# A change to a kernel

A Trainium2 kernel in raw Bass. Each change is traced through the code before it is run; then its result is given, and at the end why.

## The inputs

From the reference program:

~~~python
D_MODEL = 1024
BATCH = 1
SEQ = 512
DEPTH = 2
GRID_W = 64
CTX_LEN = 256
N_EVEN = (DEPTH + 1) // 2
N_ODD = DEPTH // 2
EPS = 1e-6
ML_HEADS = 4
ML_DK = 64
ML_DV = 128
ML_CHUNK = 64
SC_WIDTH = D_MODEL // 2
CONV_K = 3
HYB_SIZES = (ML_HEADS * ML_DK, ML_HEADS * ML_DK, ML_HEADS * ML_DV, ML_HEADS * ML_DV, 4 * ML_HEADS, SC_WIDTH, SC_WIDTH, SC_WIDTH)
HYB_IN = sum(HYB_SIZES)
HYB_OUT = ML_HEADS * ML_DV + SC_WIDTH
ATT_HEADS = 16
KV_HEADS = 4
HEAD_DIM = 64
ATT_IN = (ATT_HEADS + 2 * KV_HEADS) * HEAD_DIM
Q_BLOCK = 128
ROPE_THETA = 10000.0
MLP_HIDDEN = 4 * D_MODEL
MEM_LEN = 256
ROPE_THETA_2 = 500000.0
MLA_HEADS = 8
MLA_NOPE = 64
MLA_ROPE = 32
MLA_V = 64
MLA_Q_LORA = 384
MLA_KV_LORA = 256
DIFF_HEADS = 8
DIFF_D = 64
DIFF_ROT = DIFF_D // 4
MEM_HEADS = 4
MEM_HD = 128
N_BRANCH = 3
D_FF = 4 * D_MODEL
DEEPNORM_ALPHA = (2 * DEPTH) ** 0.25
DEEPNORM_BETA = (8 * DEPTH) ** -0.25
LN_EPS = 1e-5
MLA_OUT = MLA_HEADS * MLA_V
DIFF_QK = DIFF_HEADS * 2 * DIFF_D
def setup_inputs(seed=0):
    out = dict(first_inputs(seed))
    for name, value in second_inputs(seed + 1).items():
        if name != "x":
            out[name + "_2"] = value
    return out
def setup_inputs(seed=0):
    import zlib
    import numpy as np
    out = dict(_drawn_inputs(seed))
    spreads = {}
    factors = {'mlstm_norm_g': 5.931,
     'q_norm_g': 8.0,
     'k_norm_g': 8.0,
     'b_gate_2': 8.0,
     'mla_q_norm_2': 8.0,
     'mla_kv_norm_2': 8.0,
     'mla_w_uq_2': 3.527,
     'diff_lambda_2': 5.394,
     'diff_subln_2': 8.0}
    for name, (base, spread) in spreads.items():
        noise = np.random.default_rng([zlib.crc32(name.encode()), seed]).standard_normal(out[name].shape)
        drawn = base * np.exp(spread * noise) if base else spread * noise
        out[name] = __import__('jax').numpy.asarray(drawn.astype(out[name].dtype))
    for name, factor in factors.items():
        out[name] = (out[name] * factor).astype(out[name].dtype)
    return out
~~~

## The kernel

This version passes the check below. Parts that the changes do not touch are left out, as marked.

~~~python
from contextlib import ExitStack, contextmanager
import concourse.bass as bass
from concourse import mybir
F32, F32R, I32 = mybir.dt.float32, mybir.dt.float32r, mybir.dt.int32
ACT, ALU, AXX, AXXY = mybir.ActivationFunctionType, mybir.AluOpType, mybir.AxisListType.X, mybir.AxisListType.XY
P = 128
D, KT = 1024, 8
CTX, SEQ = 256, 512
TOK = CTX + SEQ
HALF = TOK // 2
X0 = CTX
EPS, LN_EPS = 1e-6, 1e-5
ML_HEADS, ML_DV = 4, 128
ALPHA = (2 * 2) ** 0.25
# ... lines 15 to 20 left out
X_SEGS = ((X0, SEQ),)
# ... lines 22 to 26 left out
    def next(self, n=1):
        self.k += n
        return self.base + self.k
# ... lines 30 to 32 left out
class DiffCounts:
    def __init__(self):
        self.scored, self.exps_done, self.maxima_ready, self.combined = Count(), Count(), Count(), Count()
        self.high_done, self.low_ready, self.raw_done, self.turned_ready = Count(), Count(), Count(), Count()
        self.operands_ready, self.values_ready = Count(), Count()
        self.output_done, self.roots_done, self.diag_ready, self.scaled = Count(), Count(), Count(), Count()
    def per_layer(self, engine):
        if engine == "pe":
            return [(self.exps_done, 52), (self.combined, 80), (self.low_ready, 20), (self.raw_done, 46),
# ... lines 42 to 48 stand in the diff
        self.done, self.entered, self.free = done, entered, free
        self.at, self.count, self.uses = 0, Count(), [Count() for _ in range(4)]
    def reserve(self):
        b = self.at % 4
# ... lines 53 to 93 left out
def build(nc, a, out, n_blocks, extra):
    with ExitStack() as ctx:
# ... lines 96 to 99 left out
        psum = ctx.enter_context(nc.psum_tensor("psum", [P, 8, 512], F32))
        X = sb("X", [P, KT, TOK])
        Hh, Hl = sb("Hh", [P, KT, TOK], F32R), sb("Hl", [P, KT, TOK], F32R)
        Gh, Gl = sb("Gh", [P, KT, TOK], F32R), sb("Gl", [P, KT, TOK], F32R)
        raw = sb("raw", [P, 2, WORDS])
        Wh, Wl = sb("Wh", [P, 2, WORDS], F32R), sb("Wl", [P, 2, WORDS], F32R)
        M = sb("M", [P, 4096])
# ... lines 107 to 119 left out
        lvec = sb("lvec", [P, NLVEC])
        mod = sb("mod", [P, 12, KT, 2])
# ... lines 122 to 133 left out
        tile_done = sem("tile_done")
        bank_free = [sem(f"bank_free{b}") for b in range(4)]
        acc_done, acc_free = sem("acc_done"), sem("acc_free")
        handed, hand_free = sem("handed"), sem("hand_free")
        v_chain, a_chain = sem("v_chain"), sem("a_chain")
        for_pe, for_act = sem("for_pe"), sem("for_act")
# ... lines 140 to 146 left out
        scored, exps_done, maxima_ready, combined = sem("scored"), sem("exps_done"), sem("maxima_ready"), sem("combined")
        high_done, low_ready, raw_done, turned_ready = sem("high_done"), sem("low_ready"), sem("raw_done"), sem("turned_ready")
# ... lines 149 to 157 left out
        def _(sp):
# ... lines 159 to 163 left out
            for n in range(ADA_FIRST):
# ... lines 165 to 167 left out
                sp.dma_start(M[:, s * WORDS:(s + 1) * WORDS], a["ada"][n, :, :]).then_inc(ada_landed[s], 16)
# ... lines 169 to 171 left out
            sp.dma_start(M[:, 3072:3328], a["masks"]).then_inc(masks_loaded, 16)
# ... lines 173 to 193 left out
        def _(pool):
            pool.sem_inc(w_low, 2)
            with pool.Fori(0, n_blocks // 2) as i:
                for s in range(2):
                    pool.wait_ge(w_high, 2 * i + s + 1)
                    for q in range(4):
                        c = slice(q * WORDS // 4, (q + 1) * WORDS // 4)
                        last = pool.tensor_tensor(Wl[:, s, c], raw[:, s, c], Wh[:, s, c].bitcast(F32), ALU.subtract)
                    last.then_inc(w_low, 1)
# ... lines 203 to 214 left out
NVEC, NLVEC = VEC[None], LVEC[None]
def parts_of(t0, n):
    for p0, pn, c in PARTS:
        lo, hi = max(t0, p0), min(t0 + n, p0 + pn)
# ... lines 219 to 229 left out
def hybrid_scratch(v):
    M = v["M"]
    return [M[:, i * TOK:(i + 1) * TOK] for i in (1, 2, 3)] + [M[:, 3328:4096]]
def gate_rows(v, d):
    M = v["M"]
    return M[32 * d:32 * d + 4, 0:TOK], M[64 + 32 * d:68 + 32 * d, 0:TOK]
def latent_scratch(v):
    M = v["M"]
    kv, kv_sq, q_sq = ([M[:, t * SEQ:(t + 1) * SEQ] for t in ts] for ts in ((0, 1), (2, 3), (4, 5, 6)))
    return kv, kv_sq, q_sq, M[:, 7 * SEQ:8 * SEQ], v["sc"][:, 48:52], v["sc"][:, 52:56]
def layer_norm_scratch(v):
    M, sc = v["M"], v["sc"]
    scaled = [M[:, i * SEQ:(i + 1) * SEQ] for i in range(4)]
    diags = [M[:, i * SEQ:(i + 1) * SEQ] for i in range(4, 7)]
    return scaled, diags, [sc[:, at:at + 4] for at in (32, 36, 40, 56)], sc[:, 0:8]
def norm_scratch(v, at):
    M = v["M"]
    return [M[:, at + TOK * i:at + TOK * (i + 1)] for i in range(3)], M[:, at + 3 * TOK:at + 4 * TOK]
DIFF_TILES = 6 + 8 * 13 - 2 - 2 + 2
MLA_TILES = 3 + 8 * 9 - 1 - 3 + 1
MEM_TILES = 3 * 7 + 3
# ... lines 251 to 256 stand in the diff
TWO_PI_PARTS = (6.28125, 0.0019350051879882812, 3.019916050561733e-07)
PI_BELOW = 3.1415925
ROUND = 1.5 * 2 ** 23
def act_program(nc, block, v, n_blocks, extra):
    X, M, hand, raw, Wh, psum, vec, lvec, sc, tab = (v[n] for n in ("X", "M", "hand", "raw", "Wh", "psum", "vec", "lvec", "sc", "tab"))
    S0, S1, D32 = v["S0"], v["S1"], v["D32"]
    handed, hand_free, a_chain, for_act = v["handed"], v["hand_free"], v["a_chain"], v["for_act"]
    @block.scalar
    def _(act):
        tiles = Tiles(v["tile_done"], v["loops_entered"])
        blocks, landed = [0], [Count(), Count()]
        slots, given, wants, own = [0], Count(), Count(), Count()
        p_slot, pv = [0], Count()
        def next_weights():
# ... lines 271 to 273 left out
            act.activation(Wh[:, s], raw[:, s], ACT.Copy).then_inc(v["w_high"], 1)
        def give(src, func, n, p=slice(0, P), pieces=None, **kw):
# ... lines 276 to 280 left out
            for cols, one, k in pieces:
                last = act.activation(hand[p, s, cols], one, func, **k)
            last.then_inc(handed, 1)
        def from_bank(b, n, func, p=slice(0, P), **kw):
            give(psum[p, b, 0:n], func, n, p, **kw)
        def loop(trips, n_tiles, n_blocks, n_hand, n_wants, n_pv=0, more=()):
            assert n_blocks % 2 == 0 and n_hand % 2 == 0
            counts = [(landed[0], 8 * n_blocks), (landed[1], 8 * n_blocks), (given, n_hand), (wants, n_wants), (pv, n_pv)]
            return repeat(act, trips, tiles, n_tiles, counts + list(more))
# ... lines 290 to 304 left out
        def updated_squares(k, segs):
            act.wait_ge(for_act, wants.next())
# ... lines 307 to 317 left out
        def shifted_layer_norm(bcol, residual):
            scaled, _, (_, _, variance, _), residual_b = layer_norm_scratch(v)
            tiles.skip(1)
            act.wait_ge(for_act, wants.next())
            give(variance, ACT.Sqrt, 4, bias=sc[:, 61:62])
            for k in range(KT):
                act.wait_ge(for_act, wants.next())
                bias = v["lvec"][:, bcol + k:bcol + k + 1]
                act.activation(v["Hh"][:, k, X0:TOK], scaled[k % 4], ACT.Identity, bias=bias).then_inc(handed, 1)
                if residual:
                    last = act.activation(X[:, k, X0:TOK], scaled[k % 4], ACT.Identity, scale=ALPHA, bias=residual_b[:, k:k + 1])
                else:
                    last = act.activation(X[:, k, X0:TOK], scaled[k % 4], ACT.Identity, bias=bias)
                last.then_inc(v["x_final"], 1)
        def shifted_rms(segs, layer, which, at=1024):
            shift = 0 if which == 0 else 3
            from_bank(tiles.look(act), sum(n for _, n in segs) // P, ACT.Sqrt, scale=1.0 / D, bias=sc[:, 60:61])
            scaled, _ = norm_scratch(v, at)
            for k in range(KT):
                act.wait_ge(for_act, wants.next())
                for lo, hi, c in SPANS[2 - len(segs):]:
                    last = act.activation(v["Hh"][:, k, lo:hi], scaled[k % 3][:, lo:hi],
                                          ACT.Identity, bias=v["mod"][:, 6 * layer + shift, k, c:c + 1])
                last.then_inc(handed, 1)
# ... lines 342 to 347 left out
        def mlp(segs, squared=False, centred=False):
# ... lines 349 to 375 left out
        for d in range(2):
            act.wait_ge(for_act, wants.next())
# ... lines 378 to 381 left out
            act.wait_ge(for_act, wants.next())
# ... lines 383 to 386 left out
        def projected(h, i):
# ... lines 388 to 391 left out
            if kind != 2:
                kept = (gate_raw, cu, None, last_raw)[kind]
                act.activation(kept[:, c], psum[:, b, 0:HALF], ACT.Copy).then_inc(v["bank_free"][b], 1)
# ... lines 395 to 398 left out
        for h in range(ML_HEADS):
# ... lines 400 to 402 left out
            for group, n in ((0, CTX), (1, SEQ)):
                tiles.skip(2)
                for step, (kt, dirs) in enumerate(ML_KEYS[group]):
                    act.wait_ge(for_act, wants.next())
                    for d in dirs:
                        lo, hi, dg = ml_range(group, kt, d)
# ... lines 409 to 423 left out
                act.wait_ge(for_act, wants.next())
# ... lines 425 to 434 left out
        for m in range(KT):
            used(2)
            if m == 0:
                act.dma_start(M[:, 0:1024], v["a"]["axial"]).then_inc(v["layer_loaded"], 16)
# ... lines 439 to 442 left out
        diff_counts = DiffCounts()
        attention_act(act, v, tiles, next_weights, diff_counts)
        act.wait_ge(for_act, wants.next())
        act.dma_start(M[:, 0:512].bitcast(I32), v["a"]["pos"]).then_inc(v["layer_loaded"], 16)
        for m in range(KT):
            used()
            updated_squares(m, X_SEGS)
            if m in SINE_TILES:
                t = SINE_TILES.index(m) ^ 1
                act.wait_ge(for_act, wants.next())
                act.activation(tab[:, t * SEQ:(t + 1) * SEQ], v["stage"][:, t // 2, 0:SEQ], ACT.Sin).then_inc(v["sines"], 1)
        shifted_rms(X_SEGS, 1, 1)
        act.wait_ge(for_act, wants.next())
        act.dma_start(M[:, 0:2048].rearrange("p (k t) -> p k t", t=CTX),
                      v["a"]["memT"].rearrange("(k p) t -> p k t", p=P)).then_inc(v["layer_loaded"], 16)
# ... lines 458 to 464 stand in the diff
                       next_weights, diff_counts)
        last_weights()
def second_act(act, v, tiles, used, used_centred, give, from_bank, loop, l, mlp, shifted_layer_norm, wants,
               next_weights, diff_counts):
    lvec, sc, psum = v["lvec"], v["sc"], v["psum"]
    def gate_from(b, i, m):
        at = LVEC["b_gate"] + i * KT + m
# ... lines 472 to 479 stand in the diff
            if paired:
                used(2)
            else:
# ... lines 483 to 505 left out
    latent_queries(2)
    latent_act(act, v, tiles, from_bank, next_weights, gate_from, gate, diff_counts)
    branch(0, True, True)
    diff_act(act, v, tiles, next_weights, gate_from, diff_counts)
# ... lines 510 to 515 stand in the diff
    mlp(X_SEGS, centred=True)
    shifted_layer_norm(LVEC["ln2_b"], False)
    act.wait_ge(v["x_final"], 2 * KT + 2 * KT * l)
def attention_views(v):
# ... lines 520 to 522 left out
    M = v["M"]
    q_raw, q_sq = ([M[:, (t + j) * SEQ:(t + j + 1) * SEQ] for j in range(2)] for t in (2, 4))
# ... lines 525 to 531 left out
def attention_act(act, v, tiles, next_weights, counts):
    psum, vec = v["psum"], v["vec"]
    Gh, Ph, Kh, Qh, Vh = (v[n] for n in ("Gh", "Ph", "Kh", "Qh", "Vh"))
    exp, k32, k2, q_raw, q_sq, v_raw, neg, bias, total, roots, root_q = attention_views(v)
    def exps(g, u):
        t, qt = u // 4, u % 4
        for a in range(2):
            act.wait_ge(v["maxima_ready"], counts.maxima_ready.next())
            e = exp[u % 2][:, TOK * a:TOK * (a + 1)].rearrange("p (c k) -> p c k", c=2)
            act.activation(e, psum[:, 4 + 2 * a:6 + 2 * a, 0:HALF], ACT.Exp, scale=root_q[g % 2][t][:, 2 * qt + a:2 * qt + a + 1],
                           bias=bias[:, a:a + 1], accum_out=total[:, a:a + 1]).then_inc(v["exps_done"], 1)
    def high_weights(u):
        for i in range(3):
            b = tiles.look(act)
            act.activation(key_rows(Gh, Ph, i, u % 4), psum[:, b, :].rearrange("p (k q) -> p k q", q=P),
                           ACT.Copy).then_inc(v["high_done"], 1)
    def high_output(g, t, half):
        b = tiles.look(act)
        mine, q = slice(64 * (g % 2), 64 * (g % 2) + 64), slice(X0 + 256 * half, X0 + 256 * half + 256)
        for a in range(2):
            act.activation(Gh[64 * a:64 * a + 64, 2 * g + t, q], psum[mine, b, 256 * a:256 * a + 256],
                           ACT.Copy).then_inc(v["high_done"], 1)
    def keys():
        for j in range(2):
# ... lines 556 to 558 left out
            act.activation(k2[:, c], psum[:, b, 0:HALF], ACT.Square).then_inc(v["raw_done"], 1)
        next_weights()
    def queries(t):
        b = tiles.look(act)
        act.activation(q_raw[t], psum[:, b, :], ACT.Copy, scale=vec[:, VEC["qg"]:VEC["qg"] + 1])
        act.activation(q_sq[t], psum[:, b, :], ACT.Square).then_inc(v["raw_done"], 1)
        next_weights()
    def values():
        for j in range(2):
            b = tiles.look(act)
            act.activation(v_raw[:, j * HALF:(j + 1) * HALF], psum[:, b, 0:HALF], ACT.Copy).then_inc(v["raw_done"], 1)
# ... lines 570 to 573 left out
    def high_keys():
        act.activation(Kh[:], k32, ACT.Copy).then_inc(v["high_done"], 1)
    def high_queries(t):
        act.activation(Qh[:], q_raw[t], ACT.Copy).then_inc(v["high_done"], 1)
    def high_values():
        for c, n in ((0, 4), (4, 2)):
            b = tiles.look(act)
            act.activation(Vh[:, c:c + n, :], psum[:, b, 0:n * P].rearrange("p (k d) -> p k d", d=P), ACT.Copy).then_inc(v["high_done"], 1)
# ... lines 582 to 634 left out
    psum, X, stage, soft, S0 = (v[n] for n in ("psum", "X", "stage", "soft", "S0"))
    root_q = latent_scratch(v)[4]
    Hh, Gh, Kh, Qh, Vh = (v[n] for n in ("Hh", "Gh", "Kh", "Qh", "Vh"))
# ... lines 638 to 684 left out
        more, before = h < 7, h > 0
# ... lines 686 to 711 left out
    psum, X, stage, soft, S0, S1 = (v[n] for n in ("psum", "X", "stage", "soft", "S0", "S1"))
    Hh, Gh, Kh, Qh, Vh = (v[n] for n in ("Hh", "Gh", "Kh", "Qh", "Vh"))
# ... lines 714 to 737 left out
        act.activation(X[:, tile, 0:CTX], psum[:, b, 0:CTX], ACT.Copy).then_inc(v["raw_done"], 1)
# ... lines 739 to 753 left out
        more, before = h < 7, h > 0
# ... lines 755 to 798 left out
    psum, X, stage, soft, sc = (v[n] for n in ("psum", "X", "stage", "soft", "sc"))
    Hh, Gh, Kh, Qh, Vh = (v[n] for n in ("Hh", "Gh", "Kh", "Qh", "Vh"))
# ... lines 801 to 848 left out
def pe_program(nc, block, v, n_blocks):
    Hh, Hl, Gh, Gl, Wh, Wl = (v[n] for n in ("Hh", "Hl", "Gh", "Gl", "Wh", "Wl"))
    Ph, Pl, Qh, Ql, Kh, Kl, Vh, Vl = (v[n] for n in ("Ph", "Pl", "Qh", "Ql", "Kh", "Kl", "Vh", "Vl"))
    psum, S0, S1, M, tab, diag, onesr = (v[n] for n in ("psum", "S0", "S1", "M", "tab", "diag", "onesr"))
    ones, bones, ident, rot0, rot1, rot2 = (v[n] for n in ("ones", "bones", "ident", "rot0", "rot1", "rot2"))
    @block.tensor
    def _(pe):
        tiles = Tiles(v["tile_done"], v["loops_entered"], v["bank_free"])
# ... lines 857 to 863 left out
        def loop(trips, n_tiles, n_blocks, n_ready, n_acc=0, more=()):
            return repeat(pe, trips, tiles, n_tiles, [(low, n_blocks), (ready, n_ready), (acc, n_acc)] + list(more))
# ... lines 866 to 871 left out
        def project(w, cols, act, t0, n, per_k=None, ks=range(KT), m=P):
            b = tiles.take(pe)
            for k in ks:
                if per_k:
                    wait_ready(per_k)
                mm = mm3(psum[0:m, b, 0:n], (w[0][:, k, cols], w[1][:, k, cols]),
                         (act[0][:, k, t0:t0 + n], act[1][:, k, t0:t0 + n]), k == ks[0], k == ks[-1])
            mm.then_inc(v["tile_done"], 1)
        def project_tokens(w, cols, act_tile, token_tiles, ks=range(KT)):
# ... lines 881 to 886 left out
            mm.then_inc(v["tile_done"], 1)
# ... lines 888 to 896 left out
                            mm.then_inc(v["tile_done"], 1)
        def exact(dst_rows, n, lhsT, rhs):
            b = tiles.take(pe)
            pe.matmul(psum[0:dst_rows, b, 0:n], lhsT, rhs, start=True, stop=True).then_inc(v["tile_done"], 1)
        H, G = (Hh, Hl), (Gh, Gl)
# ... lines 902 to 911 left out
                column_sums(tiles.take(pe), 0, S0).then_inc(v["tile_done"], 1)
# ... lines 913 to 919 left out
            column_sums(b, 4, S1).then_inc(v["tile_done"], 1)
# ... lines 921 to 923 left out
        def rms_stats(segs, at=1024):
# ... lines 925 to 931 left out
            mm.then_inc(v["tile_done"], 1)
# ... lines 933 to 936 left out
        def back(segs, beside=None):
# ... lines 938 to 943 left out
        def mlp(segs, beside=None):
# ... lines 945 to 984 left out
                    mm.then_inc(v["tile_done"], 1)
# ... lines 986 to 992 left out
            mm.then_inc(v["tile_done"], 1)
# ... lines 994 to 1010 left out
            mm.then_inc(v["tile_done"], 1)
        pe.wait_ge(v["rows_done"], 2)
        point, weighed = 0, Count(2 + ML_GIVEN)
        for h in range(ML_HEADS):
# ... lines 1015 to 1035 left out
            for group, g0, n in ((0, 0, CTX), (1, X0, SEQ)):
# ... lines 1037 to 1041 left out
                def values(kt, d, count):
# ... lines 1043 to 1048 left out
                    lo, hi, _ = ml_range(group, kt, d)
                    c, first, last = slice(lo, hi), d not in started, count
# ... lines 1051 to 1053 left out
                    pe.matmul(psum[:, 6 + j, c], onesr[:], Pl[:, s, c], start=False, stop=last).then_inc(v["acc_done"], 1)
# ... lines 1055 to 1060 left out
                            True, True).then_inc(v["tile_done"], 1)
# ... lines 1062 to 1078 left out
        for ks in ((0, 1, 2, 4, 5, 6), (7,), (3,)):
# ... lines 1080 to 1085 left out
                    mm.then_inc(v["tile_done"], 1)
# ... lines 1087 to 1093 left out
        diff_counts = DiffCounts()
# ... lines 1095 to 1101 left out
        with loop(2, SECOND_TILES, 162, SECOND_READY, 0, diff_counts.per_layer("pe")):
# ... lines 1103 to 1105 left out
                column_sums(tiles.take(pe), 0, squares).then_inc(v["tile_done"], 1)
# ... lines 1107 to 1121 left out
            cq = [tuple(g[:, 4 + t, X0:TOK] for g in G) for t in range(3)]
            latent_pe(pe, v, tiles, weights, project, mm3, exact, cq, n_block, lambda: square_sums(q_sq[0]), diff_counts)
            tools = tiles, weights, project, wait_ready, mm3, psum, v["tile_done"]
            branch(pe, tools, H, G, True, lambda: None)
            last_spread = diff_pe(pe, v, tiles, weights, project, mm3, exact, diff_counts)
            branch(pe, tools, H, G, False, last_spread)
            memory_pe(pe, v, tiles, weights, project, mm3, diff_counts)
# ... lines 1129 to 1135 stand in the diff
            layer_stats()
def attention_pe(pe, v, tiles, weights, project, project_first, mm3, exact, counts):
    psum, hand, ident, ones, bones, rot0 = (v[n] for n in ("psum", "hand", "ident", "ones", "bones", "rot0"))
    H, G, Ph, Pl = (v["Hh"], v["Hl"]), (v["Gh"], v["Gl"]), v["Ph"], v["Pl"]
# ... lines 1140 to 1142 left out
    def scores(g, u):
        q = slice(u % 4 * P, (u % 4 + 1) * P)
        if g or u:
            pe.wait_ge(v["exps_done"], counts.exps_done.next(2))
        if u % 4 == 0:
            pe.wait_ge(v["operands_ready"], counts.operands_ready.next())
        for c in range(2):
            k = slice(c * HALF, (c + 1) * HALF)
            for i, (x, y) in enumerate(((Qh, Kh), (Qh, Kl), (Ql, Kh))):
                for a in range(2):
                    rows = slice(64 * a, 64 * a + 64)
                    mm = pe.matmul(psum[:, 4 + 2 * a + c, 0:HALF], x[rows, q], y[rows, k], start=i == 0, stop=i == 2)
                    if i == 2:
                        mm.then_inc(v["scored"], 1)
# ... lines 1157 to 1165 left out
            mm.then_inc(v["tile_done"], 1)
# ... lines 1167 to 1176 left out
        mm.then_inc(v["tile_done"], 1)
    def keys():
        w = weights()
        for t0, n in ALL_SEGS:
# ... lines 1181 to 1183 left out
    def square_sums(t):
        b = tiles.take(pe)
        pe.wait_ge(v["raw_done"], counts.raw_done.next(3 if t == 0 else 1))
# ... lines 1187 to 1194 left out
        mm.then_inc(v["tile_done"], 1)
# ... lines 1196 to 1205 left out
    def turned_values():
        pe.wait_ge(v["raw_done"], counts.raw_done.next(2))
# ... lines 1208 to 1211 left out
            mm.then_inc(v["tile_done"], 1)
# ... lines 1213 to 1258 left out
    psum, X, stage, S0, ident, rot1 = (v[n] for n in ("psum", "X", "stage", "S0", "ident", "rot1"))
    Hh, Hl, Qh, Ql, Kh, Kl, Vh, Vl = (v[n] for n in ("Hh", "Hl", "Qh", "Ql", "Kh", "Kl", "Vh", "Vl"))
# ... lines 1261 to 1275 left out
        mm.then_inc(v["tile_done"], 1)
# ... lines 1277 to 1285 left out
        mm.then_inc(v["tile_done"], 1)
    def turned_values(head):
        b = tiles.take(pe)
        for tt in range(4):
            mm = pe.transpose(psum[:, b, tt * P:(tt + 1) * P], X[:, 4 + 2 * (head % 2) + tt // 2, tt % 2 * P:(tt % 2 + 1) * P], ident)
        mm.then_inc(v["tile_done"], 1)
# ... lines 1292 to 1298 left out
            mm.then_inc(v["tile_done"], 1)
# ... lines 1300 to 1306 left out
        mm.then_inc(v["tile_done"], 1)
# ... lines 1308 to 1317 left out
        more, before = h < 7, h > 0
# ... lines 1319 to 1343 left out
    psum, X, stage, S1, diag = (v[n] for n in ("psum", "X", "stage", "S1", "diag"))
    Hh, Hl, Qh, Ql, Kh, Kl, Vh, Vl = (v[n] for n in ("Hh", "Hl", "Qh", "Ql", "Kh", "Kl", "Vh", "Vl"))
# ... lines 1346 to 1360 left out
        mm.then_inc(v["tile_done"], 1)
# ... lines 1362 to 1367 left out
        for tt in range(4):
            mm = pe.transpose(psum[:, b, tt * P:(tt + 1) * P], X[:, 6 + tt // 2, tt % 2 * P:(tt % 2 + 1) * P], ident)
        mm.then_inc(v["tile_done"], 1)
# ... lines 1371 to 1377 left out
        mm.then_inc(v["tile_done"], 1)
# ... lines 1379 to 1383 left out
        mm.then_inc(v["tile_done"], 1)
# ... lines 1385 to 1398 left out
        mm.then_inc(v["tile_done"], 1)
# ... lines 1400 to 1404 left out
        for tt in range(2):
            mm = pe.transpose(psum[:, b, tt * P:(tt + 1) * P], X[:, 6, tt * P:(tt + 1) * P], ident)
        mm.then_inc(v["tile_done"], 1)
# ... lines 1408 to 1411 left out
            pe.matmul(psum[:, b, :], ones, diag[:].rearrange("p b q -> p (b q)"), start=True, stop=True).then_inc(v["tile_done"], 1)
        return issue
    for h in range(8):
        more, before = h < 7, h > 0
# ... lines 1416 to 1444 left out
def memory_pe(pe, v, tiles, weights, project, mm3, counts):
    psum, X, stage, ident = (v[n] for n in ("psum", "X", "stage", "ident"))
    H, G = (v["Hh"], v["Hl"]), (v["Gh"], v["Gl"])
# ... lines 1448 to 1464 left out
            mm.then_inc(v["tile_done"], 1)
# ... lines 1466 to 1473 left out
        mm.then_inc(v["tile_done"], 1)
# ... lines 1475 to 1477 left out
        for tt in range(2):
            mm = pe.transpose(psum[:, b, tt * P:(tt + 1) * P], X[:, 6, tt * P:(tt + 1) * P], ident)
        mm.then_inc(v["tile_done"], 1)
# ... lines 1481 to 1497 left out
def branch(pe, tools, H, G, paired, between=None):
    tiles, weights, project, wait_ready, mm3, psum, tile_done = tools
    for m in range(0, KT, 2):
# ... lines 1501 to 1506 left out
        if begun:
# ... lines 1508 to 1524 left out
            product(one, left, ks - 1, ks).then_inc(tile_done, 1)
            product(two, right, ks // 2, ks).then_inc(tile_done, 1)
# ... lines 1527 to 1533 left out
def dve_program(nc, block, v, a, out):
    X, M, tab, hand, psum, S0, S1 = (v[n] for n in ("X", "M", "tab", "hand", "psum", "S0", "S1"))
    Hh, Hl, Gh, Gl, Kh, Kl, Qh, Ql, Vh, Vl, Ph, Pl = (v[n] for n in ("Hh", "Hl", "Gh", "Gl", "Kh", "Kl", "Qh", "Ql", "Vh", "Vl", "Ph", "Pl"))
    vec, lvec, mod, sc, ident, ones, diag, acol = (v[n] for n in ("vec", "lvec", "mod", "sc", "ident", "ones", "diag", "acol"))
# ... lines 1538 to 1540 left out
    def _(dve):
        tiles = Tiles(v["tile_done"], v["loops_entered"])
        chain, took, pv, spread = Count(), Count(), Count(), Count()
        slot, p_slot = [0], [0]
        A = sc[:, 0:16]
        def do(ins):
            ins.then_inc(chain_sem, 1)
            dve.wait_ge(chain_sem, chain.next())
        def tt(dst, x, y, op):
            do(dve.tensor_tensor(dst, x, y, op))
        def ts(dst, x, s0, op0, s1=None, op1=None):
            do(dve.tensor_scalar(dst, x, s0, s1, op0, op1) if op1 else dve.tensor_scalar(dst, x, s0, None, op0))
        def stt(dst, x, s, y, op0, op1):
            do(dve.scalar_tensor_tensor(out=dst, in0=x, scalar=s, in1=y, op0=op0, op1=op1))
        def cp(dst, x):
            do(dve.tensor_copy(dst, x))
        def split(hi, lo, x):
            cp(hi, x)
            tt(lo, x, hi.bitcast(F32), ALU.subtract)
# ... lines 1560 to 1568 left out
            dve.sem_inc(v["hand_free"], 1)
# ... lines 1570 to 1572 left out
        def free(b):
            dve.sem_inc(v["bank_free"][b], 1)
        def tt_last(b, dst, x, y, op):
            dve.tensor_tensor(dst, x, y, op).then_inc(v["bank_free"][b], 1)
        def for_pe():
            dve.sem_inc(v["for_pe"], 1)
        def for_act():
            dve.sem_inc(v["for_act"], 1)
        def loop(trips, n_tiles, n_hand, n_pv=0, links=512, more=()):
            return repeat(dve, trips, tiles, n_tiles, [(took, n_hand), (pv, n_pv)] + list(more), (chain_sem, chain, links))
# ... lines 1583 to 1597 left out
        def rms(segs, layer, which, at=1024):
            shift, scale = (0, 1) if which == 0 else (3, 4)
            T, diags = norm_scratch(v, at)
# ... lines 1601 to 1610 left out
            for lo, hi, c in parts:
                w = (hi - lo) // P
                col = sc[:, 40 + lo // P:40 + hi // P]
                dve.tensor_tensor(diags[:, lo:hi].rearrange("p (b q) -> p b q", q=P), ident.unsqueeze(1).broadcast_to([P, w, P]),
                                  col.unsqueeze(2).broadcast_to([P, w, P]), ALU.mult).then_inc(v["for_pe"], 1)
            for k in range(KT + 2):
                if k < KT:
# ... lines 1618 to 1631 stand in the diff
            _, (centre_diag, _, _), (centre, _, _, _), _ = layer_norm_scratch(v)
            if m == 1:
                tt(S0[:], x(0), x(1), ALU.add)
# ... lines 1635 to 1640 left out
            if m > 1:
                tt(S0[:], S0[:], x(m), ALU.add)
            if m == KT - 1:
                for_pe()
# ... lines 1645 to 1652 stand in the diff
                add_centred_square(KT - 1)
                for_pe()
        def add_centred_square(k):
            sq = take(SEQ)
            if k == 0:
                cp(S1[:], sq)
            else:
                tt(S1[:], S1[:], sq, ALU.add)
# ... lines 1661 to 1664 left out
        def layer_norm(gcol, bcol, residual):
# ... lines 1666 to 1675 left out
            for_act()
            spread_columns(shift_diag, shift)
            do(dve.reciprocal(root, take(4)))
            give_back()
            spread_columns(root_diag, root)
            dve.wait_ge(v["spread_done"], spread.next())
            for k in range(KT + 2):
                if k < KT:
# ... lines 1684 to 1709 stand in the diff
                if beside:
                    beside(m)
            add_squares(KT - 1, segs)
            for_pe()
        def hidden(segs):
            for m in range(KT):
                for t0, w in segs:
                    b = look()
# ... lines 1718 to 1726 stand in the diff
            with loop(3, 16 * n, 8 * n):
                for m in range(KT):
                    add_gated(m, segs, part)
                hidden(segs)
        def probabilities(lo, hi, times):
# ... lines 1732 to 1737 left out
            dve.tensor_tensor(Pl[:, s, lo:hi], e, Ph[:, s, lo:hi].bitcast(F32), ALU.subtract).then_inc(v["hand_free"], 1)
# ... lines 1739 to 1784 left out
        t0, f = tab[0:4, 0:TOK], tab[0:4, TOK:2 * TOK]
# ... lines 1786 to 1852 left out
        for h in range(ML_HEADS):
# ... lines 1854 to 1875 left out
            for group, g0, n in ((0, 0, CTX), (1, X0, SEQ)):
                steps = ML_KEYS[group]
                def masked(step):
# ... lines 1879 to 1882 left out
                    else:
# ... lines 1884 to 1886 left out
                        add.then_inc(v["for_act"], 1)
                b = look()
                dve.tensor_copy(S0[:, 0:n], psum[:, b, 0:n]).then_inc(v["bank_free"][b], 1)
# ... lines 1890 to 1893 left out
                for step, (kt, dirs) in enumerate(steps):
                    b = look()
                    for d in dirs:
                        lo, hi, _ = ml_range(group, kt, d)
# ... lines 1898 to 1907 left out
                T = tab[:, 0:n]
# ... lines 1909 to 1942 left out
        diff_counts = DiffCounts()
# ... lines 1944 to 1983 left out
        add_gated_squared(X_SEGS, 6 + 2, rotary_tables)
        rms(X_SEGS, 1, 1)
        dve.wait_ge(v["sines"], 4)
        for_act()
# ... lines 1988 to 1994 stand in the diff
        dve.sem_inc(v["layer_used"], 1)
        diff_counts.exps_done.next(2)
        with loop(2, SECOND_TILES, 192 + 2 * KT - 72 - 32 + 3 - 8, 0, links=8192, more=diff_counts.per_layer("dve") + [(spread, 7)]) as l:
# ... lines 1998 to 2052 left out
            tt(neg_lam, neg_lam, lvec[:, LVEC["lam0"]:LVEC["lam0"] + 1], ALU.subtract)
            low_latent(2)
            for_pe()
            tt(q_sq[0], q_sq[0], q_sq[2], ALU.add)
            for_pe()
            def gate(b=None):
                b = look() if b is None else b
# ... lines 2060 to 2065 stand in the diff
                    if not es:
                        gates = [look(), look()]
                    for j in range(2):
                        b = look()
                        dst = M[:, (m + j) * SEQ:(m + j + 1) * SEQ]
# ... lines 2071 to 2073 left out
                        else:
                            tt(S0[:], psum[:, b, :], e, ALU.mult)
                            tt(dst, dst, S0[:], ALU.add)
                        give_back()
                        free(b)
                        if not es:
# ... lines 2080 to 2085 stand in the diff
            begun = diff_dve(dve, v, look, free, do, tt, tt_last, ts, stt, (sinD, cosD), neg_lam, gain, gate, for_pe, diff_counts)
# ... lines 2087 to 2095 stand in the diff
                free(b)
                centred_sums(m)
# ... lines 2098 to 2104 stand in the diff
def attention_dve(dve, v, look, free, do, tt, tt_last, ts, stt, counts):
    psum, vec, S0, ident, M = (v[n] for n in ("psum", "vec", "S0", "ident", "M"))
    Gh, Gl, Ph, Pl, Kh, Kl, Qh, Ql, Vh, Vl = (v[n] for n in ("Gh", "Gl", "Ph", "Pl", "Kh", "Kl", "Qh", "Ql", "Vh", "Vl"))
    exp, k32, k2, q_raw, q_sq, v_raw, neg, bias, total, roots, root_q = attention_views(v)
    cosA, sinA = M[:, 0:SEQ], M[:, SEQ:2 * SEQ]
    diag = v["hand"][:].rearrange("p s c -> p (s c)")[:, 0:TOK].rearrange("p (b q) -> p b q", q=P)
    def maxima(g, u):
        t, qt = u // 4, u % 4
        for a in range(2):
            dve.wait_ge(v["scored"], counts.scored.next(3 if a == 0 else 1))
# ... lines 2115 to 2117 left out
    def combine(u):
        dve.wait_ge(v["exps_done"], counts.exps_done.next(2))
# ... lines 2120 to 2123 left out
    def high(n=1):
        dve.wait_ge(v["high_done"], counts.high_done.next(n))
# ... lines 2126 to 2142 left out
        low, bank, hi = Gl[rows[1], 2 * g + t, q], psum[mine, b, 256:512], Gh[rows[1], 2 * g + t, q].bitcast(F32)
# ... lines 2144 to 2148 left out
    def raw_taken(n=1):
        for _ in range(n):
            b = look()
            dve.wait_ge(v["raw_done"], counts.raw_done.next())
# ... lines 2153 to 2242 left out
def latent_dve(dve, v, look, free, do, tt, tt_last, ts, tables, root_q, query_roots, gate, for_pe, counts):
    psum, stage, soft, S0, S1 = (v[n] for n in ("psum", "stage", "soft", "S0", "S1"))
    Hh, Hl, Gh, Gl, Kh, Kl, Qh, Ql, Vh, Vl = (v[n] for n in ("Hh", "Hl", "Gh", "Gl", "Kh", "Kl", "Qh", "Ql", "Vh", "Vl"))
    X = v["X"]
# ... lines 2247 to 2324 left out
        hi, lo = (x.rearrange("p (a t) -> p a t", t=CTX) for x in ((Qh[:], Ql[:]), (Kh[:, 0:SEQ], Kl[:, 0:SEQ]))[c])
# ... lines 2326 to 2340 left out
        more, before = h < 7, h > 0
# ... lines 2342 to 2370 left out
    psum, X, stage, soft, S0, ident = (v[n] for n in ("psum", "X", "stage", "soft", "S0", "ident"))
    Hh, Hl, Gh, Gl, Kh, Kl, Qh, Ql, Vh, Vl = (v[n] for n in ("Hh", "Hl", "Gh", "Gl", "Kh", "Kl", "Qh", "Ql", "Vh", "Vl"))
# ... lines 2373 to 2415 left out
        hi, lo = ((Qh[:], Ql[:]), (Kh[:, 0:SEQ], Kl[:, 0:SEQ]))[c]
# ... lines 2417 to 2444 left out
        more, before = h < 7, h > 0
# ... lines 2446 to 2503 left out
    psum, stage, soft, sc = (v[n] for n in ("psum", "stage", "soft", "sc"))
    Hh, Hl, Gh, Gl, Kh, Kl, Qh, Ql, Vh, Vl = (v[n] for n in ("Hh", "Hl", "Gh", "Gl", "Kh", "Kl", "Qh", "Ql", "Vh", "Vl"))
# ... lines 2506 to 2578 left out
        part = m[rows, cols:cols + width]
# ... lines 2580 to 2710 left out
    lvec = np.zeros((2, P, NLVEC), f32)
# ... lines 2712 to 2737 left out
~~~

## The check

Each version is built for the chip and then run in the instruction-level simulator with its race detector on. The run must end, and the outputs must be finite and agree with the reference within bounds. A version can fail by a data race, a semaphore race, a deadlock, NaN or inf, wrong values, a read of memory that it has not written, or a refusal by the build. The simulator fills memory that was never written with NaN and refuses most reads of bytes that still belong to an earlier tile. The race detector takes semaphore waits and drains, with what follows from them, as order. Queue order serves between TensorE's matmuls and transposes, except in the row-tile case below; on another engine it does not order a compute instruction's write after an earlier compute instruction's read, whatever the distance. It also counts as data races, when nothing orders them, two engines on one PSUM bank and 32-partition quadrant, reads included; two matmuls from different row tiles of one tiling mode into one bank and quadrant; and two Pool instructions in which different Q7 cores both read or both write the same 16 partitions, the cores being counted from each operand's start partition. A wait on an engine's compute instruction covers its earlier compute instructions. Most reads of SBUF or PSUM bytes last written under another tensor's name are refused, padding included.

## Change 1, to the kernel above

~~~diff
--- before.py
+++ after.py
@@ -42,7 +42,7 @@
                     (self.operands_ready, 20), (self.values_ready, 20), (self.output_done, 8), (self.diag_ready, 8)]
         if engine == "act":
             return [(self.maxima_ready, 56), (self.turned_ready, 24), (self.scaled, 8)]
-        return [(self.scored, 104), (self.exps_done, 52), (self.high_done, 152), (self.raw_done, 46),
+        return [(self.scored, 104), (self.exps_done, 52), (self.high_done, 160), (self.raw_done, 46),
                 (self.output_done, 8), (self.roots_done, 8)]
 class Tiles:
     def __init__(self, done, entered, free=None):
@@ -251,6 +251,7 @@
 SECOND_READY = 22 + 2 + 2 + 2 + KT + 2 + 8 + 4 * 8 + 2
 SECOND_TILES = ((1, 10 + MLA_TILES + 16 + DIFF_TILES + 16 + MEM_TILES + 26 + 8), (3, 16), (1, 8 + 2))
 SINE_TILES = (2, 3, 4, 5)
+OUT_ORDER = (4, 5, 0, 1, 2, 3, 6, 7)
 CENTRED = ((), (), (), (), (0, 1), (2, 3, 4), (5, 6), (7,))
 MASKED = -1.0e30
 TWO_PI = 6.283185307179586
@@ -458,7 +459,7 @@
         mlp(X_SEGS)
         act.wait_ge(v["layer_loaded"], 48)
         act.sem_inc(v["exps_done"], 2)
-        with loop(2, SECOND_TILES, 162, 192 - 104 - 10, 18 + 2 * KT, 0, diff_counts.per_layer("act")) as l:
+        with loop(2, SECOND_TILES, 162, 192 - 104 - 10, 18 + 2 * KT + 2, 0, diff_counts.per_layer("act")) as l:
             act.wait_ge(v["layer_used"], 1 + l)
             act.dma_start(lvec[:], v["a"]["lvec"][l, :, :]).then_inc(v["layer_loaded"], 16)
             second_act(act, v, tiles, used, used_centred, give, from_bank, loop, l, mlp, shifted_layer_norm, wants,
@@ -472,8 +473,14 @@
         from_bank(b, SEQ, ACT.Sigmoid, bias=lvec[:, at:at + 1])
     def gate(i, m):
         gate_from(used(), i, m)
+    def high_sums(ms):
+        act.wait_ge(v["for_act"], wants.next())
+        for m in ms:
+            act.activation(v["Gh"][:, m, X0:TOK], v["M"][:, m * SEQ:(m + 1) * SEQ], ACT.Copy).then_inc(v["high_done"], 1)
     def branch(i, paired, begun):
         for m in range(0, KT, 2):
+            if i == 2 and m == 6:
+                high_sums(OUT_ORDER[:2])
             if m or not begun:
                 gate(i, m)
                 gate(i, m + 1)
@@ -510,6 +517,7 @@
     branch(1, False, True)
     memory_act(act, v, tiles, next_weights, gate, diff_counts)
     branch(2, True, True)
+    high_sums(OUT_ORDER[2:])
     for m in range(KT):
         used_centred(m)
     shifted_layer_norm(LVEC["ln1_b"], True)
@@ -1129,7 +1137,7 @@
             branch(pe, tools, H, G, True, lambda: None)
             for m in range(KT):
                 w = weights()
-                project(w, slice(0, P), G, X0, SEQ, per_k=1 if m == 0 else 0)
+                project(w, slice(0, P), G, X0, SEQ, per_k=1 if m == 0 else 0, ks=OUT_ORDER)
                 centre(m)
             layer_stats()
             mlp(X_SEGS, centre)
@@ -1618,14 +1626,16 @@
                     for lo, hi, c in parts:
                         if k == 0:
                             dve.wait_ge(v["spread_done"], spread.next())
-                        stt(T[k % 3][:, lo:hi], X[:, k, lo:hi], A[:, 8 * c + k:8 * c + k + 1], psum[:, 5 - c, 0:hi - lo],
-                            ALU.mult, ALU.mult)
-                    for_act()
+                        last = dve.scalar_tensor_tensor(out=T[k % 3][:, lo:hi], in0=X[:, k, lo:hi], scalar=A[:, 8 * c + k:8 * c + k + 1],
+                                                        in1=psum[:, 5 - c, 0:hi - lo], op0=ALU.mult, op1=ALU.mult)
+                    last.then_inc(v["for_act"], 1)
                 if k > 1:
                     dve.wait_ge(v["handed"], took.next())
                     for lo, hi, c in parts:
-                        stt(Hl[:, k - 2, lo:hi], T[(k - 2) % 3][:, lo:hi], mod[:, 6 * layer + shift, k - 2, c:c + 1],
-                            Hh[:, k - 2, lo:hi].bitcast(F32), ALU.add, ALU.subtract)
+                        last = dve.scalar_tensor_tensor(out=Hl[:, k - 2, lo:hi], in0=T[(k - 2) % 3][:, lo:hi],
+                                                        scalar=mod[:, 6 * layer + shift, k - 2, c:c + 1],
+                                                        in1=Hh[:, k - 2, lo:hi].bitcast(F32), op0=ALU.add, op1=ALU.subtract)
+                    do(last)
                     for_pe()
         def centred_sums(m):
             x = lambda k: X[:, k, X0:TOK]
@@ -1645,8 +1655,7 @@
             if m == 4:
                 dve.wait_ge(v["spread_done"], spread.next())
             for k in CENTRED[m]:
-                tt(x(k), x(k), psum[:, 5, :], ALU.subtract)
-                for_act()
+                dve.tensor_tensor(x(k), x(k), psum[:, 5, :], ALU.subtract).then_inc(v["for_act"], 1)
                 if k > 0:
                     add_centred_square(k - 1)
             if m == KT - 1:
@@ -1684,26 +1693,35 @@
                     tt(x(k), x(k), psum[:, 6, :], ALU.subtract)
                     if k == 0:
                         dve.wait_ge(v["spread_done"], spread.next())
-                    stt(T[k % 4], x(k), lvec[:, gcol + k:gcol + k + 1], psum[:, 4, :], ALU.mult, ALU.mult)
-                    for_act()
+                    dve.scalar_tensor_tensor(out=T[k % 4], in0=x(k), scalar=lvec[:, gcol + k:gcol + k + 1], in1=psum[:, 4, :],
+                                             op0=ALU.mult, op1=ALU.mult).then_inc(v["for_act"], 1)
                 if k > 1:
                     dve.wait_ge(v["handed"], took.next())
-                    stt(Hl[:, k - 2, X0:TOK], T[(k - 2) % 4], lvec[:, bcol + k - 2:bcol + k - 1],
-                        Hh[:, k - 2, X0:TOK].bitcast(F32), ALU.add, ALU.subtract)
-                    for_pe()
-        def add_gated(m, segs, part):
+                    last = dve.scalar_tensor_tensor(out=Hl[:, k - 2, X0:TOK], in0=T[(k - 2) % 4], scalar=lvec[:, bcol + k - 2:bcol + k - 1],
+                                                    in1=Hh[:, k - 2, X0:TOK].bitcast(F32), op0=ALU.add, op1=ALU.subtract)
+                    if k < KT + 1:
+                        last.then_inc(v["for_pe"], 1)
+                    else:
+                        do(last)
+                        for_pe()
+        def add_gated(m, segs, part, followed=False):
             for t0, n in segs:
                 b = look()
                 if part is None:
-                    stt(X[:, m, t0:t0 + n], X[:, m, t0:t0 + n], 1.0, psum[:, b, 0:n], ALU.mult, ALU.add)
+                    last = dve.scalar_tensor_tensor(out=X[:, m, t0:t0 + n], in0=X[:, m, t0:t0 + n], scalar=1.0, in1=psum[:, b, 0:n],
+                                                    op0=ALU.mult, op1=ALU.add)
                 else:
                     for lo, hi, c in parts_of(t0, n):
-                        stt(X[:, m, lo:hi], psum[:, b, lo - t0:hi - t0], mod[:, part, m, c:c + 1], X[:, m, lo:hi],
-                            ALU.mult, ALU.add)
-                free(b)
+                        last = dve.scalar_tensor_tensor(out=X[:, m, lo:hi], in0=psum[:, b, lo - t0:hi - t0], scalar=mod[:, part, m, c:c + 1],
+                                                        in1=X[:, m, lo:hi], op0=ALU.mult, op1=ALU.add)
+                if followed and t0 + n == TOK:
+                    do(last)
+                    free(b)
+                else:
+                    last.then_inc(v["bank_free"][b], 1)
         def add_gated_squared(segs, part, beside=None):
             for m in range(KT):
-                add_gated(m, segs, part)
+                add_gated(m, segs, part, followed=True)
                 for_act()
                 if m > 0:
                     add_squares(m - 1, segs)
@@ -1718,9 +1736,10 @@
                     r = take(w)
                     free(b)
                     tt(r, r, r, ALU.mult)
-                    split(Gh[:, m, t0:t0 + w], Gl[:, m, t0:t0 + w], r)
+                    cp(Gh[:, m, t0:t0 + w], r)
+                    do(dve.tensor_tensor(Gl[:, m, t0:t0 + w], r, Gh[:, m, t0:t0 + w].bitcast(F32), ALU.subtract))
+                    for_pe()
                     give_back()
-                    for_pe()
         def mlp(segs, part):
             n = len(segs)
             hidden(segs)
@@ -1988,7 +2007,7 @@
         mlp(X_SEGS, 6 + 5)
         dve.wait_ge(v["layer_loaded"], 48)
         for m in range(KT):
-            add_gated(m, X_SEGS, 6 + 5)
+            add_gated(m, X_SEGS, 6 + 5, followed=True)
             split(Hh[:, m, X0:TOK], Hl[:, m, X0:TOK], X[:, m, X0:TOK])
             for_pe()
             split(Gh[:, m, 0:CTX], Gl[:, m, 0:CTX], M[:, m * CTX:(m + 1) * CTX])
@@ -2060,6 +2079,11 @@
                 e = take(SEQ)
                 free(b)
                 return e
+            def low_sums(ms):
+                for m in ms:
+                    dve.wait_ge(v["high_done"], diff_counts.high_done.next())
+                    dve.tensor_tensor(Gl[:, m, X0:TOK], M[:, m * SEQ:(m + 1) * SEQ], Gh[:, m, X0:TOK].bitcast(F32),
+                                      ALU.subtract).then_inc(v["for_pe"], 1)
             def branch(n, begun, beside=None):
                 for m in range(0, KT, 2):
                     es = begun if m == 0 else None
@@ -2080,6 +2104,9 @@
                             free(gates[j])
                     if beside and m == 0:
                         beside()
+                    if n == 2 and m == 4:
+                        for_act()
+                        low_sums(OUT_ORDER[:2])
             begun, twin_operands = latent_dve(dve, v, look, free, do, tt, tt_last, ts, (sinM, cosM, sinD, cosD), root_q,
                                               lambda: inverse_roots(root_q), gate, for_pe, diff_counts)
             branch(0, begun, twin_operands)
@@ -2087,9 +2114,8 @@
             branch(1, begun)
             begun = memory_dve(dve, v, look, free, do, tt, ts, stt, gate, for_pe, diff_counts)
             branch(2, begun)
-            for m in range(KT):
-                split(Gh[:, m, X0:TOK], Gl[:, m, X0:TOK], M[:, m * SEQ:(m + 1) * SEQ])
-                for_pe()
+            for_act()
+            low_sums(OUT_ORDER[2:])
             for m in range(KT):
                 b = look()
                 stt(X[:, m, X0:TOK], X[:, m, X0:TOK], ALPHA, psum[:, b, :], ALU.mult, ALU.add)
@@ -2098,7 +2124,7 @@
             layer_norm(LVEC["ln1_g"], LVEC["ln1_b"], True)
             mlp(X_SEGS, None)
             for m in range(KT):
-                add_gated(m, X_SEGS, None)
+                add_gated(m, X_SEGS, None, followed=True)
                 centred_sums(m)
             layer_norm(LVEC["ln2_g"], LVEC["ln2_b"], False)
             dve.sem_inc(v["layer_used"], 1)
~~~

### Trace

1. Hunks in order.
- `per_layer`: DVE's `high_done` goes from 152 to 160 per trip.
- `OUT_ORDER = (4, 5, 0, 1, 2, 3, 6, 7)` is added at module level.
- ACT's second loop: `n_wants` gains 2.
- `high_sums` on ACT: one `for_act` wait, then copies from M tiles to Gh tiles, each adding to `high_done`. It is called before the gates of m=6 in branch 2 and again after that branch.
- PE's output projection takes `ks=OUT_ORDER`.
- `rms`: the T write signals `for_act` itself; the Hl writes of one k share one chain link.
- `centred_sums`: the x(k) subtraction signals `for_act` itself.
- `layer_norm`: T signals `for_act`; Hl signals `for_pe`, and only the last is chained.
- `add_gated`: signals `bank_free` from the instruction unless `followed`.
- `hidden`: `for_pe` moves ahead of `give_back`.
- `low_sums` on DVE writes Gl and signals `for_pe`, with two `for_act()` calls.

2. Counts. `high_sums` increments `high_done` once per tile, 2+6 = 8 per layer. `low_sums` calls `diff_counts.high_done.next()` 8 times, and 152+8 = 160. DVE adds two `for_act()` calls, and ACT adds two `wants.next()`, matching `+ 2`. On `for_pe`, the old loop gave 8 and `low_sums` gives 2+6 = 8, so `SECOND_READY` stays right. The hand count is untouched: neither the old split nor the new copies use `hand`.

3. PE order. `project` with `per_k=1` waits once per k, in the order 4,5,0,1,2,3,6,7; DVE signals in that same order. Could PE take the early signals for something else during m=6 of branch 2? No printed DVE line signals `for_pe` there, though the body of PE's `branch` is left out. The flags are `k == ks[0]` and `k == ks[-1]`, so start falls on 4 and stop on 7. The weight index is also k, so the sum covers the same eight products.

4. Are M tiles 4 and 5 final when copied? DVE reaches `if n == 2 and m == 4` after both j of m=4. Their last write is `tt(dst, dst, S0[:], ALU.add)`, chained by `do`, and `for_act()` follows it. Tiles 0 to 3 are also final, but wait for the second call; 6 and 7 come in m=6, before the second `for_act()`. ACT's wait therefore covers each M write.

5. May Gh and Gl tiles 4 and 5 be overwritten while PE runs m=6 of branch 2? Branch 2 is paired, and memory has 4 heads of 128, which is four tiles of 128 rows. Choosing 4,5 rather than 0,1 fits an output kept in G tiles 0 to 3. The lines that place it and read it (in memory_act, memory_dve and the product body) are left out, so this cannot be closed from a printed line. Reads of G 4,5 by the diff branch ended before branch 2's tiles, which DVE has looked at; its `for_act` carries that order to ACT. For tiles 0 to 3, the second `for_act()` follows every `look` of branch 2.

6. The new operands. ACT copies SBUF fp32 to F32R, as `high_keys` does. DVE takes M and `Gh.bitcast(F32)`, both SBUF tiles over all 128 partitions, so the start quadrants agree. `v`, `wants` and `SEQ` are visible in `second_act`; `diff_counts` is in DVE's closure. DVE waits `high_done` for tile m before reading Gh there, and PE's `for_pe` wait reaches the Gh write through DVE's wait.

7. Deadlock at the new meeting point. ACT stops before gate 6 until DVE finishes m=4. For that DVE needs gates 4,5 and products 4,5. ACT has issued both gates and then `used(2)` for the pair, hence passed those products and prepared weights beyond them. DVE can finish m=4 with nothing more from ACT, signal, and then wait for `high_done`; ACT's next instructions give it. PE may be held on banks or weights for gate 6, but neither engine needs that PE work at this point. The second meeting has the same shape.

8. `rms`, k by hand. k=0 writes T[0] and k=1 writes T[1], each signalling `for_act`. k=2 writes T[2], waits `handed`, then reads T[0]. Is that same-engine read ordered without a chain? The Trainium skill's Vector page says the drain does not make such a read safe. Here ACT waits for T[0]'s signal before copying and raising `handed`, so the semaphore path orders it. k=3 overwrites T[0]: DVE's read ended with `do(last)` at k=2, and ACT's read ended by `handed`. With two parts, only the last instruction signals, which covers the earlier one. At k=9 a chained Hl closes the PSUM reads as well.

9. `layer_norm`. k=4 rewrites T[0], which Hl read at k=2 with only a `for_pe` signal. At k=3, and again at k=4, `tt(x(k), ...)` comes first with a chain wait, covering that read. ACT's second read of T[0], writing X, precedes its `handed` for tile 1, taken at k=3. ACT overwrites X tile k only after `for_act` from the instruction that read x(k). The last two are k=8 with `then_inc`, then k=9 with `do` and `for_pe()`, so signals stay in order.

10. `centred_sums`. m=4 gives k=0, then k=1 back to back, on distinct tiles and each with its own signal. Then `add_centred_square(0)` chains. m=5 and m=6 chain after every k; m=7 ends with squares 6 and 7. Thus `layer_norm` reads chained x, and the later reads of S1 are chained too.

11. `add_gated`. Unfollowed use is in the MLP loop: X tile m is written once per trip, and `hidden` chains eight tiles before the next trip reads it. The exit also lies after `hidden`. Followed use in the output pass and the squares reads X straight away; with `X_SEGS`, 256+512 = 768 = TOK, so `do(last)` runs. For two segments the first is covered by the chain on the one ending at TOK; `ALL_SEGS` is left out, and halves fit the other code. Could a mixed `bank_free` increment race? PE takes a bank again only after its previous release, so the next `free` on that bank comes after the instruction's signal.

12. `hidden`. Gl is chained before `for_pe()`, and r's last reader is that same instruction, so the later `give_back()` is safe. `low_sums(OUT_ORDER[2:])` is followed by a chained `stt`, so the later M scratch writes come after its M reads; ACT's M reads are before `high_done`.

13. Weighing. No fault is met in the printed lines. The riskiest new access is the early overwrite of G tiles 4 and 5 during branch 2, whose readers are partly left out; what supports it is `high_sums(OUT_ORDER[:2])` against a four-tile memory output. Its data order is closed by `dve.wait_ge(v["high_done"], diff_counts.high_done.next())`. Every dropped chain wait has a later chain or a round trip through ACT. The forecast is a pass, with a data race or wrong values as the remaining risk.

Verdict before the run: it passes the check (chance of passing: 87 in 100).

### Result

The version passed the check. It also gave the right result on a Trainium2 chip.

## Why change 1 passed

A near version failed with a data race:

~~~text
RaceCondition: Single-core race (core 0)
READ(X) without proper synchronization with prior op WRITE(X) which is DVE instruction #648, but this READ is only synchronized with DVE instructions through #647.
Prior Instruction I-20918 : DVE TensorScalarPtr wait:S[tile_done]>=226 out=[dt.float32@X_set:[[6144, 128], [1, 256]]] in=[dt.float32@psum_set+512:[[4096, 128], [1, 256]], dt.float32@mod_set+33:[[192, 128], [1, 1]], dt.float32@X_set:[[6144, 128], [1, 256]]] op0=AluOpType.mult reverse0=False op1=AluOpType.add reverse1=False apply_transpose=False is_tensor_scalar_addr=False is_scalar_tensor_tensor=True is_tensor_tensor_scan=False negate_second_output=False 
[cut]
~~~

From that version to this one (the hunks that bear on the fault; 3 others are left out):

~~~diff
--- before.py
+++ after.py
@@ -1698,7 +1698,12 @@
                 if k > 1:
                     dve.wait_ge(v["handed"], took.next())
-                    dve.scalar_tensor_tensor(out=Hl[:, k - 2, X0:TOK], in0=T[(k - 2) % 4], scalar=lvec[:, bcol + k - 2:bcol + k - 1],
-                                             in1=Hh[:, k - 2, X0:TOK].bitcast(F32), op0=ALU.add, op1=ALU.subtract).then_inc(v["for_pe"], 1)
-        def add_gated(m, segs, part):
+                    last = dve.scalar_tensor_tensor(out=Hl[:, k - 2, X0:TOK], in0=T[(k - 2) % 4], scalar=lvec[:, bcol + k - 2:bcol + k - 1],
+                                                    in1=Hh[:, k - 2, X0:TOK].bitcast(F32), op0=ALU.add, op1=ALU.subtract)
+                    if k < KT + 1:
+                        last.then_inc(v["for_pe"], 1)
+                    else:
+                        do(last)
+                        for_pe()
+        def add_gated(m, segs, part, followed=False):
             for t0, n in segs:
                 b = look()
@@ -1710,8 +1715,12 @@
                         last = dve.scalar_tensor_tensor(out=X[:, m, lo:hi], in0=psum[:, b, lo - t0:hi - t0], scalar=mod[:, part, m, c:c + 1],
                                                         in1=X[:, m, lo:hi], op0=ALU.mult, op1=ALU.add)
-                last.then_inc(v["bank_free"][b], 1)
+                if followed and t0 + n == TOK:
+                    do(last)
+                    free(b)
+                else:
+                    last.then_inc(v["bank_free"][b], 1)
         def add_gated_squared(segs, part, beside=None):
             for m in range(KT):
-                add_gated(m, segs, part)
+                add_gated(m, segs, part, followed=True)
                 for_act()
                 if m > 0:
~~~

The place most likely to break is a dropped chain wait ahead of a bare signal. `add_gated_squared` calls `add_gated`, then `for_act()`, which is `dve.sem_inc`. The Trainium skill's PSUM page states that a sequencer-only increment may fire while an engine instruction is still in flight, so it does not show that X has landed. With `followed=True` and `t0 + n == TOK`, `do(last)` waits for the write before `free(b)` and `for_act()`. An earlier segment carries only `bank_free`, but by the check's rule a wait on an engine's compute instruction covers its earlier compute instructions.

The near version had only `last.then_inc(v["bank_free"][b], 1)`. Its message names a DVE write to X, 256 columns wide, scaled by `mod_set+33`. Since 33 = 2·16 + 0·2 + 1, that is part 2, tile 0, c = 1, so likely the first layer's squares pass. The message says the read is ordered only through #647, one short of #648. The cut hides the reader; likely it is ACT's `updated_squares`, released by `for_act()`.

In the kernel before the change, `stt` went through `do`, which supplied that wait. The MLP loop's unfollowed calls are safe because `hidden` chains before X is read again.

The trace in hindsight. The forecast was right. Step 11 decided it: X is read straight away in the squares and output passes, and `do(last)` runs because the last segment ends at TOK (with `X_SEGS`, 256+512 = 768). It did not spell out that a bare `for_act()` would otherwise release ACT early, and step 13 ranked the G tiles as the riskiest access instead. Step 5 rested on left-out lines for where memory keeps its output, step 7 on the unprinted `used` and PE branch body, and step 11 on the unprinted `ALL_SEGS`. The pass settles, for this check, the doubts about G tiles 4 and 5 and the new meeting point; the right result on the chip agrees.

To carry over. When a chained write is changed to signal only one semaphore, list every later plain increment on that engine that releases a reader of the written bytes, and check that a completion wait still stands before it.
